# A change to a kernel

A Trainium2 kernel in raw Bass. Each change is traced through the code before it is run; then its result is given, and at the end why.

## The inputs

From the reference program:

~~~python
D_MODEL = 1024
BATCH = 1
SEQ = 128
DEPTH = 2
DEC_BATCH = 1
DEC_SEQ = 128
PAST_LEN = 128
GRID_W = 64
HEAD_DIM = 64
N_MOD = 6
RMS_EPS = 1e-6
N_ATTN_LAYERS = (DEPTH + 1) // 2
N_REC_LAYERS = DEPTH // 2
A_HEADS = D_MODEL // (2 * HEAD_DIM)
A_KV_HEADS = A_HEADS // 4
WINDOW = 128
ROPE_BASE = 10000.0
QBLK = 128
B_HEADS = D_MODEL // (2 * HEAD_DIM)
NA_ROWS = 8
NA_COLS = 16
C_DIM = D_MODEL // 2
C_SHORT = 3
C_EMB = 33
C_FFN = 64
HYENA_MIN_DECAY = math.log(1e-2) / 1.5
HYENA_MAX_DECAY = math.log(1e-2) / 0.3
D_KDIM = 128
D_VDIM = 128
D_HEADS = (D_MODEL // 2) // D_VDIM
D_CHUNK = 32
N_EXPERTS = 64
TOP_K = 8
D_EXPERT = 256
D_SHARED = 256
ROUTE_SCALE = 2.5
MOE_BLK = 128
A_Q = A_HEADS * HEAD_DIM
A_KV = A_KV_HEADS * HEAD_DIM
B_W = B_HEADS * HEAD_DIM
ATTN_SPLITS = (A_Q, A_KV, A_KV, B_W, B_W, B_W)
ATTN_IN = A_Q + 2 * A_KV + 3 * B_W
D_KTOT = D_HEADS * D_KDIM
D_VTOT = D_HEADS * D_VDIM
REC_SPLITS = (3 * C_DIM, D_KTOT, D_KTOT, D_KTOT, D_VTOT, D_VTOT)
~~~

The reference program's inputs, by name, type and shape:

~~~text
x_prompt: float32 [1, 128, 1024]
x_sample: float32 [1, 128, 1024]
cache_a_k: float32 [1, 1, 128, 2, 64]
cache_a_v: float32 [1, 1, 128, 2, 64]
cache_b_k: float32 [1, 1, 128, 8, 64]
cache_b_v: float32 [1, 1, 128, 8, 64]
state_d_fwd: float32 [1, 1, 4, 128, 128]
state_d_bwd: float32 [1, 1, 4, 128, 128]
c: float32 [1, 1024]
c_ctx: float32 [1024]
w_ada: float32 [2, 1024, 6144]
b_ada: float32 [2, 6144]
norm_mix: float32 [2, 1024]
norm_ffn: float32 [2, 1024]
w_in_attn: float32 [1, 1024, 2304]
w_out_attn: float32 [1, 1024, 1024]
sink_a: float32 [1, 8]
rpb_b: float32 [1, 8, 15, 31]
w_in_rec: float32 [1, 1024, 4096]
w_out_rec: float32 [1, 1024, 1024]
conv_w: float32 [1, 3, 1536]
conv_b: float32 [1, 1536]
filt_w1: float32 [1, 33, 64]
filt_b1: float32 [1, 64]
filt_w2: float32 [1, 64, 64]
filt_b2: float32 [1, 64]
filt_w3: float32 [1, 64, 64]
filt_b3: float32 [1, 64]
filt_freq: float32 [1, 64]
filt_w4: float32 [1, 64, 1024]
d_skip: float32 [1, 512]
lb_fwd: float32 [2, 512]
lb_bwd: float32 [2, 512]
norm_d: float32 [1, 128]
w_router: float32 [2, 1024, 64]
router_bias: float32 [2, 64]
w_gate: float32 [2, 64, 1024, 256]
w_up: float32 [2, 64, 1024, 256]
w_down: float32 [2, 64, 256, 1024]
ws_gate: float32 [2, 1024, 256]
ws_up: float32 [2, 1024, 256]
ws_down: float32 [2, 256, 1024]
final_norm: float32 [1024]
~~~

## The kernel

This version passes the check below. Parts that the changes do not touch are left out, as marked.

~~~python
from contextlib import ExitStack
import math
import numpy as np
import concourse.bass as bass
from concourse import mybir
F32 = mybir.dt.float32
BF16 = mybir.dt.bfloat16
I32 = mybir.dt.int32
U8 = mybir.dt.uint8
U32 = mybir.dt.uint32
ALU = mybir.AluOpType
ACT = mybir.ActivationFunctionType
AX = mybir.AxisListType.X
P = 128
D = 1024
KC = D // P
G = 2
NT = 4
# ... lines 19 to 21 left out
EPS = 1e-6
NE, FE = 64, 256
HD = 64
# ... lines 25 to 27 left out
GRID_W, NA_COLS = 64, 16
NHD = 4
# ... lines 30 to 34 left out
BIG = 1e30
# ... lines 36 to 40 left out
V = U // 2
def constants():
# ... lines 43 to 48 stand in the diff
        if back:
            u, x = P - 1 - u, P - 1 - x
        blocks = []
        for m in LEVELS:
            mid = (x // (2 * m)) * 2 * m + m
            blocks.append(np.where((x // m) % 2 == 1, (u >= mid) & (u <= x), (u > x) & (u < mid)))
        blocks.append(u <= x)
        return np.concatenate(blocks, axis=1)
# ... lines 57 to 78 left out
    pos = np.stack([t // GRID_W, t % GRID_W], axis=1)
# ... lines 80 to 82 left out
    cs = np.clip(col - NA_COLS // 2, 0, GRID_W - NA_COLS)
# ... lines 84 to 95 left out
    return (place, np.concatenate(list(out.values()), axis=1).astype(np.float32),
            np.concatenate(masks, axis=1).astype(np.float32))
def trunk_kernel(nc, A, out, place):
    stages = []
# ... lines 100 to 105 left out
    UNITS = [(0, True, hk, 0, 4) for hk in range(2)] + [(0, False, r, 0, 4) for r in range(2)]
    UNITS += [(1, True, hk, b, 2) for hk in range(2) for b in (0, 2)]
    UNITS += [(1, False, r, b, 2) for r in range(2) for b in (0, 2)]
    NU = len(UNITS)
# ... lines 110 to 122 left out
    for l in range(2):
        if l == 1:
            stages += [("hTmix1", 4)] + [(("gate", i, 1), 1) for i in range(8)]
            stages += [("proj1", 16), ("hyena", 6)]
            for g in range(G):
                stages += [(f"glaT{g}", 3)] + [(("E", g, n), 1) for n in range(8)]
                for lev in range(8):
                    stages += [(("S", g, lev), 1)]
                    stages += [(("E", g, 8 + 2 * lev + n), 1) for n in range(2)] if lev < 4 else []
# ... lines 132 to 143 stand in the diff
            return ctx.enter_context(nc.sbuf_tensor(name, shape, dt))
        def sem(name):
            return ctx.enter_context(nc.semaphore(name))
        ncst = max(b for _, b in place.values())
        cst = sb("cst", [P, ncst])
        lmask = sb("lmask", [P, 8 * P], U8)
        x = sb("x", [P, G, D])
        xn = sb("xn", [P, G, D])
        hT = sb("hT", [P, KC, G * P])
# ... lines 153 to 156 left out
        wk = big[:, 20480:32768]
        cvec = sb("cvec", [P, G, KC])
        csg = sb("csg", [P, G, KC])
        cT = sb("cT", [P, KC, ROWS])
        mod = sb("mod", [P, 2, 4, KC, G])
        gain = sb("gain", [P, 4, KC])
        bmod = sb("bmod", [P, 2, 4, KC])
        wr = sb("wr", [P, KC, NE])
# ... lines 165 to 168 left out
        gx = sb("gx", [P, G, NU_E])
        rkg = sb("rkg", [P, G, NU_E, 4], BF16)
        cnt = sb("cnt", [P, NE])
        top = sb("top", [P, 8])
        onehot = sb("onehot", [P, 2, G, 2, CAP], BF16)
        back = sb("back", [P, G * P], BF16)
        sl = sb("sl", [P, 2])
        eint = sb("eint", [P, NX], I32)
# ... lines 177 to 183 stand in the diff
        banks = [ctx.enter_context(nc.psum_tensor(f"bank{i}", [P, 512], F32)) for i in range(8)]
        def cs(name, a=0, n=None):
            lo, hi = place[name]
            return cst[:, lo + a:(lo + a + n if n is not None else hi)]
        ident = cs("ident")
# ... lines 189 to 192 left out
        first4 = wk[:, 8192:12288].rearrange("p (c n) -> p c n", c=KC)
# ... lines 194 to 198 left out
        pbuf = wk[:, 5760:6784].rearrange("p (a n) -> p a n", a=2)
        pTbuf = wk[:, 6784:7808].rearrange("p (a n) -> p a n", a=2)
# ... lines 201 to 206 stand in the diff
        shf = wk[:, 6144:8192].rearrange("p (b a n) -> p b a n", b=2, a=2)
        hyt = wk[:, 8192:10240].rearrange("p (g a n) -> p g a n", g=G, a=2)
        hyp = wk[:, 6144:6656]
        spec = sb("spec", [P, 3, 512])
# ... lines 211 to 219 left out
        E = wk[:, 0:8192].rearrange("p (r h l t) -> p r h l t", r=2, h=NHD, l=8)
# ... lines 221 to 224 left out
        QK = hT[:, :, :].rearrange("p (b a h) t -> p b a (h t)", b=2, a=2)
# ... lines 226 to 228 left out
        hg = wk[:, 7168:7168 + 2 * KC * P].rearrange("p (b c t) -> p b c t", b=2, c=KC)
# ... lines 230 to 234 left out
        pick = wk[:, 11712:12096].rearrange("p (r k e) -> p r k e", r=NX, k=3)
        pe1 = wk[:, 12096:12224].rearrange("p (r e) -> p r e", r=NX)
# ... lines 237 to 242 stand in the diff
        fng = wk[:, 2048:3072]
        mm_done = sem("mm_done")
        ev_done = sem("ev_done")
        cst0_in, cst_in = sem("cst0_in"), sem("cst_in")
        x_in = sem("x_in")
# ... lines 248 to 262 left out
        dve_step, act_step, pool_step = sem("dve_step"), sem("act_step"), sem("pool_step")
        c_sig, c_ready = sem("c_sig"), sem("c_ready")
# ... lines 265 to 270 stand in the diff
        sh_gu, sh_sg, sh_h, sh_y = (sem(f"sh_{k}") for k in ("gu", "sg", "h", "y"))
# ... lines 272 to 279 left out
        OV = [{k: sem(f"over{l}_{k}") for k in ("in", "gu", "sg", "step", "h", "y", "add")} for l in range(2)]
# ... lines 281 to 297 left out
        T = {k: n for n, k in enumerate(sequence)}
        order = [w_cols[name, l][i] for name, l, i in sequence]
        tile_job = []
        for name, l, i in sequence:
            if name == "ada":
                tile_job += [J["ada", i, l]]
# ... lines 304 to 310 stand in the diff
        def slot(n):
            if SLOT[n] == 3:
                return first4
            return wring[:, SLOT[n], :].rearrange("p (c n) -> p c n", c=KC)[:, :, 0:order[n].shape[2]]
        def tile_ready(eng, n):
            eng.wait_ge(wt_in[SLOT[n]], 16 * (USE[n] + 1))
        MB = [[banks[(J[f"pos{l}"] + 1 + i) % 8] for i in range(8)] for l in range(2)]
# ... lines 318 to 324 left out
        def fill(pe, j):
            if j >= 8:
                pe.wait_ge(ev_done, j - 7)
            return banks[j % 8]
        def take(eng, j):
            eng.wait_ge(mm_done, j + 1)
            if j:
                eng.wait_ge(ev_done, j)
            return banks[j % 8]
        def drained(eng, j):
            eng.wait_ge(ev_done, j + 1)
        def decayed(eng, lev, which, parts):
# ... lines 337 to 339 left out
            dst = QK[:, lev % 2, which, :].rearrange("p (h t) -> p h t", h=NHD)
            for src, r, k in parts:
                ins = eng.tensor_tensor(par(dst, k), par(glaT[:, src], k), par(E[:, r, :, lev - 1, :], k), ALU.mult)
# ... lines 343 to 345 left out
        def _(sp):
            sp.dma_start(cvec[:, 0, :], A["c_ctx"].rearrange("(p c) -> p c", c=KC)).then_inc(cvec_in, 16)
            sp.dma_start(cvec[:, 1, :], A["c"].rearrange("a (p c) -> (a p) c", c=KC)).then_inc(cvec_in, 16)
            def load_tiles(a, b, early=()):
                for n in range(a, b):
                    if BEFORE[n] is not None and BEFORE[n] not in early:
                        sp.wait_ge(mm_done, tile_job[BEFORE[n]] + 1)
                    sp.dma_start(slot(n), order[n]).then_inc(wt_in[SLOT[n]], 16)
                    if n == 0:
                        sp.dma_start(cst[:, 0:early_cst], A["cst"][:, 0:early_cst]).then_inc(cst0_in, 16)
                    if n == 1:
                        sp.dma_start(x[:, 0, :], A["x_prompt"][0]).then_inc(x_in, 16)
                        sp.dma_start(x[:, 1, :], A["x_sample"][0]).then_inc(x_in, 16)
                    if n == 4:
                        sp.dma_start(cst[:, early_cst:], A["cst"][:, early_cst:]).then_inc(cst_in, 16)
            def load_gate_up(k, wg, wu, s):
                for i, w in enumerate((wg, wu)):
                    sp.dma_start(gu_slot[k][:, i], w.rearrange("(p c) f -> p c f", c=KC)).then_inc(s, 16)
            def load_down(k, wd, s):
                sp.dma_start(d_slot[k], wd.rearrange("(p c) n -> p c n", c=2)).then_inc(s, 16)
            def of(w, l, e):
                return A[w][l, bass.ds(e, 1)].rearrange("a k n -> (a k) n") if not isinstance(e, int) else A[w][l, e]
# ... lines 368 to 374 stand in the diff
                for e in (1, 2, 3, 0):
                    if e == 0:
                        sp.wait_ge(sh_gu, l + 1)
                    load_gate_up(e, of("w_gate", l, e), of("w_up", l, e), gu_in[l][e])
                    if e == 0:
                        sp.wait_ge(sh_y, l + 1)
                    load_down(e, of("w_down", l, e), d_in[l][e])
                def load_pair(p, j, ids):
                    sp.wait_ge(gu_done, l * NP + p - 1)
                    for q in range(2):
                        load_gate_up(2 * j + q, of("w_gate", l, ids[q]), of("w_up", l, ids[q]), gu_in[l][2 * j + q])
                    sp.wait_ge(y_filled, 2 * (l * NP + p - 1))
# ... lines 387 to 391 left out
                sp.wait_ge(res_ready, l + 1)
                load_pair(NP - 1, 0, [sp.value_load(eint[0:1, r:r + 1], min_val=0, max_val=NE - 1) for r in range(NX)])
                sp.wait_ge(flag_ready, l + 1)
                ov = OV[l]
                with sp.If(sp.value_load(flagi[0:1, 0:1], min_val=0, max_val=1) > 0):
                    sp.wait_ge(gu_done, (l + 1) * NP)
                    sp.wait_ge(y_filled, 2 * (l + 1) * NP)
                    with sp.Fori(0, NE) as e:
                        sp.wait_ge(ov["y"], 4 * e)
                        load_gate_up(0, of("w_gate", l, e), of("w_up", l, e), ov["in"])
                        load_down(0, of("w_down", l, e), ov["in"])
                    sp.wait_ge(ov["y"], 4 * NE)
# ... lines 404 to 410 stand in the diff
                return src.unsqueeze(0).to_broadcast([P, n])
            pool.memset(cT[:, :, :], 0.0).then_inc(c_ready, 1)
            pool.memset(bkeep, 0.0).then_inc(row_zero, 1)
            for i, (w, l) in enumerate([("norm_mix", 0), ("norm_mix", 1), ("norm_ffn", 0), ("norm_ffn", 1)]):
                pool.dma_start(gain[:, i, :], A[w][l].rearrange("(p c) -> p c", c=KC)).then_inc(gain_in, 16)
            for l in range(2):
                for i, v in enumerate((0, 1, 3, 4)):
                    pool.dma_start(bmod[:, l, i, :], A["b_ada"][l, v * D:(v + 1) * D].rearrange("(p c) -> p c", c=KC)).then_inc(gain_in, 16)
# ... lines 419 to 438 left out
            pool.dma_start(wr[:, :, :], A["w_router"][0].rearrange("(p c) e -> p c e", c=KC)).then_inc(wr_in, 16)
            for h in range(8):
                for r in range(2):
                    src = bass.AP(A["rpb_b"].tensor, (h * 15 + 7 - r) * 31 + 15 - (GRID_W - 1), [[1, GRID_W], [31, 2], [1, GRID_W]])
                    pool.dma_start(nab_in[64 * r:64 * r + 64, h, :].rearrange("p (a k) -> p a k", a=2), src).then_inc(att_in, 16)
# ... lines 444 to 446 left out
            pool.dma_start(cv_b, A["cache_b_v"][0, 0].rearrange("t h d -> t (h d)")).then_inc(att_in, 16)
# ... lines 448 to 454 stand in the diff
            pool.dma_start(lb1[:, 0:512], row(A["lb_fwd"][1], 512)).then_inc(gla_in, 16)
# ... lines 456 to 460 left out
            for g in range(G):
                for b in range(3):
                    if n == 0:
                        drained(pool, J["proj1"] + 5)
# ... lines 465 to 473 left out
            def keys(g):
                for lev in range(1, 8):
                    if lev in (1, 5):
                        drained(pool, J["E", g, 7 if lev == 1 else 15])
                    if lev >= 3:
                        pool.wait_ge(mm_done, J["S", g, lev - 2] + 1)
                    decayed(pool, lev, 1, ((1, 0, 0), (2, 1, 1))).then_inc(k_ready, 1)
            keys(0)
            for r, o in enumerate(("new_d_fwd", "new_d_bwd")):
                drained(pool, J["tailS"] + r)
                pool.dma_start(out[o][0, 0].rearrange("h k v -> k h v"),
# ... lines 485 to 491 stand in the diff
                pool.dma_start(out[o][0], fin[:, g, :]).then_inc(y_out, 16)
            pool.wait_ge(kv_out, 64)
            pool.wait_ge(st_out, 32)
# ... lines 495 to 510 stand in the diff
                for g in range(G):
                    bk = fill(pe, j + g)
                    for c in range(KC):
                        mm = pe.matmul(bk[:, 0:w.shape[2]], hT[:, c, g * P:(g + 1) * P], w[:, c, :],
                                       start=(c == 0), stop=(c == KC - 1))
                    mm.then_inc(mm_done, 1)
            def project(stage, l, name, last_stage):
                drained(pe, last_stage)
                for i in range(len(w_cols[name, l])):
                    project_tile(J[stage] + 2 * i, T[name, l, i])
# ... lines 521 to 678 left out
            def gla(g):
# ... lines 680 to 723 left out
                mm.then_inc(mm_done, 1)
                if g == 0:
                    for r in range(2):
                        pe.matmul(fill(pe, J["tailE"] + r)[:, :], cs("tail", r * P, P), pr[:, CF + r * 512:CF + r * 512 + 512],
                                  start=True, stop=True).then_inc(mm_done, 1)
                    for r in range(2):
                        pe.wait_ge(ko_ready, r + 1)
                        bk = fill(pe, J["tailS"] + r)
                        for h in range(NHD):
# ... lines 733 to 746 stand in the diff
                        bk = fill(pe, J[f"tok{l}"] + 2 * g + half)
                        for i in range(4):
                            mm = pe.transpose(bk[:, i * P:(i + 1) * P], hT[:, 4 * half + i, g * P:(g + 1) * P], ident)
                        mm.then_inc(mm_done, 1)
            def positions(l):
                pe.wait_ge(mask_ready, l + 1)
                bk = fill(pe, J[f"pos{l}"])
                before, ones = cs("tail", P, P), cs("ones")
# ... lines 755 to 758 left out
                pe.matmul(bk[:, 2 * NE:3 * NE], ones, sel[:, 1, :], start=False, stop=True).then_inc(mm_done, 1)
            def dense_half(w2, bk):
                for f in range(2):
                    for c in range(KC):
                        w = w2[:, c, :].rearrange("p (j f) -> p f j", f=2)[:, f, :]
                        mm = pe.matmul(bk[:, f * 256:(f + 1) * 256], w, hT[:, c, :], start=(c == 0), stop=(c == KC - 1))
                return mm
            def dense_down(wd, outs, done, each):
                for i in range(4):
                    g, half = i // 2, i % 2
                    for f in range(2):
                        mm = pe.matmul(outs[i][:, :], hbd[:, f * 256 + g * P:f * 256 + (g + 1) * P],
                                       wd[:, f, half * 512:(half + 1) * 512], start=(f == 0), stop=(each and f == 1))
# ... lines 772 to 778 stand in the diff
                dense_half(gu_slot[0][:, 1], MB[l][2]).then_inc(sh_gu, 1)
            def shared_down(l):
                pe.wait_ge(sh_h, l + 1)
                pe.wait_ge(d_in[l][0], 16)
                pe.wait_ge(ev_done, J[f"pos{l}"] + 1)
                dense_down(d_slot[0], ACC[l], sh_y, False)
            def experts(l):
# ... lines 786 to 864 left out
                with pe.If(pe.value_load(flagi[0:1, 0:1], min_val=0, max_val=1) > 0):
                    pe.wait_ge(acc_read, l + 1)
                    with pe.Fori(0, NE) as e:
# ... lines 868 to 872 left out
                        pe.wait_ge(ov["add"], 4 * e)
                        dense_down(d_slot[0], ACC[l], ov["y"], True)
            for l in range(2):
                if l == 0:
                    before_attention()
                    attention()
                    ready = lambda g: drained(pe, AJ["v", NU - 1])
                else:
                    transposes("hTmix1", xn, lambda g: pe.wait_ge(xn_ready, 4 + g + 1))
                    kept_gates()
                    project("proj1", 1, "in", J["hTmix1"] + 3)
                    hyena()
                    gla(0)
# ... lines 886 to 894 stand in the diff
                experts(l)
        @block.scalar
        def _(act):
            steps = [0]
            def link(ins):
                steps[0] += 1
                ins.then_inc(act_step, 1)
# ... lines 902 to 930 stand in the diff
            def oT(l):
                for g in range(G):
                    for half in range(2):
                        j = J[f"oT{l}"] + 2 * g + half
                        bk = take(act, j)
                        act.activation(hT[:, 4 * half:4 * half + 4, g * P:(g + 1) * P],
                                       bk[:, :].rearrange("p (c t) -> p c t", c=4), ACT.Copy).then_inc(ev_done, 1)
            def softmaxes():
                for kind, u in ATT:
# ... lines 940 to 950 left out
                    for i in range(n):
                        a = act.activation(pbuf[:, u % 2, i * w:(i + 1) * w], bk[:, i * w:(i + 1) * w], ACT.Exp,
                                           bias=s[:, 1, i:i + 1], accum_out=s[:, 2, i:i + 1])
# ... lines 954 to 974 left out
            def gla(g):
# ... lines 976 to 978 left out
                for n in range(16):
                    i, r, h = n // 8, n // 4 % 2, n % 4
                    bk = take(act, J["E", g, n])
                    act.activation(E[:, r, h, 4 * i:4 * i + 4, :].rearrange("p l t -> p (l t)"), bk[:, :],
                                   ACT.Exp).then_inc(ev_done, 1)
                if g == 0:
                    for r in range(2):
                        bk = take(act, J["tailE"] + r)
                        act.activation(QK[:, 1, r, :], bk[:, :], ACT.Exp).then_inc(ev_done, 1)
                    for r in range(2):
# ... lines 989 to 997 stand in the diff
            def tokens(l):
                for n in range(4):
                    act.wait_ge(mm_done, J[f"tok{l}"] + n + 1)
                    bk = banks[(J[f"tok{l}"] + n) % 8]
                    act.activation(xb[:, n // 2, 0, 4 * (n % 2):4 * (n % 2) + 4, :].rearrange("p c t -> p (c t)"), bk[:, :],
                                   ACT.Copy).then_inc(split_ready, 1)
            def dense_sigmoid(s, bk):
                act.activation(sgd, bk[:, :], ACT.Sigmoid).then_inc(s, 1)
            def experts(l):
# ... lines 1007 to 1010 left out
                def half_a(p, b):
                    after(act, hga_filled, base + p + 1)
                    act.activation(hg[:, b, 0:4, :], tb[:, :].rearrange("p (c t) -> p c t", c=4), ACT.Copy).then_inc(hga_ev, 1)
# ... lines 1014 to 1016 left out
                def top_parts(p):
                    after(act, sl_ready, base + p + 1)
                    for half in range(2):
                        after(act, y_filled, 2 * (base + p) + half + 1)
                        act.activation(ysp[:, 0, half * 512:(half + 1) * 512], yb[half][:, :], ACT.Copy,
                                       scale=sl[:, 1:2]).then_inc(y1_ready, 1)
# ... lines 1023 to 1048 left out
            act.wait_ge(cvec_in, 32)
            act.activation(csg[:, :, :], cvec[:, :, :], ACT.Sigmoid).then_inc(c_sig, 1)
# ... lines 1051 to 1057 stand in the diff
                            act.wait_ge(farg_ready, i + 1)
                            act.activation(fact[:, 3, :], fact[:, 0, :], ACT.Sin).then_inc(hf_ready, 1)
                        elif kind == "spec":
                            copy_job(J["spec", i, 0], spec[:, i, :])
                        elif kind == "in" and i == 0:
                            for g in range(G):
                                bk = take(act, J["in", 0, 0] + g)
                                act.activation(proj[:, g, 0:512].rearrange("p (h k d) -> p k h d", k=2, d=HD),
                                               bk[:, :].rearrange("p (k h d) -> p k h d", k=2, d=HD), ACT.Copy).then_inc(ev_done, 1)
# ... lines 1067 to 1071 left out
                else:
# ... lines 1073 to 1077 left out
                    gla(0)
                    act.wait_ge(st_out, 32)
# ... lines 1080 to 1088 stand in the diff
            sumsq(9)
        @block.vector
        def _(dve):
            steps = [0]
            def link(ins):
                steps[0] += 1
                ins.then_inc(dve_step, 1)
                dve.wait_ge(dve_step, steps[0])
            def norm(n):
# ... lines 1098 to 1104 stand in the diff
                    dve.tensor_scalar(xn[:, g, :], x[:, g, :], st[:, 4 + g:5 + g], None, ALU.mult).then_inc(xn_ready, 1)
                else:
# ... lines 1107 to 1112 stand in the diff
            def ada_gate(i, l):
                bk = take(dve, J["gate", i, l])
                half, g = i // 2 % 2, i % 2
                c = slice(half * 512, (half + 1) * 512)
                if l == 0:
                    dve.wait_ge(brow_in, 32)
                    dve.tensor_tensor(gates[:, g, i // 4, c], bk[:, :], brow[i // 4][:, c], ALU.add).then_inc(ev_done, 1)
                else:
                    dve.tensor_copy(gates[:, g, i // 4, c], bk[:, :]).then_inc(ev_done, 1)
            def ada_mod(i, l):
                j = J["mod", i, l]
                for h in range(2):
                    bk = take(dve, j + h)
                    src = bk[:, :].rearrange("p (c q r) -> p c r q", c=4, q=NT)[:, :, 0:G, :]
                    dve.tensor_reduce(mod[:, l, i, 4 * h:4 * h + 4, :], src, AX, ALU.add).then_inc(ev_done, 1)
                dve.wait_ge(gain_in, 16 * 12)
                drained(dve, j + 1)
# ... lines 1130 to 1132 left out
                if i % 2:
# ... lines 1134 to 1136 left out
                    dve.sem_inc(mod_ready, 1)
            def before_attention():
                for kind, i in PRE:
                    if kind == "ada":
                        ada_tile(i)
                    else:
                        ada_mod(i, 0)
# ... lines 1144 to 1149 stand in the diff
                    elif kind == "gate":
                        ada_gate(i, 0)
                    elif kind == "mod":
                        ada_mod(i, 0)
                    elif kind == "filt":
                        filter_layer(i)
                    elif kind == "filtw":
# ... lines 1157 to 1208 left out
            def attention():
# ... lines 1210 to 1236 left out
                def values(u):
                    g, is_a, half, b0, n = UNITS[u]
                    bk = take(dve, AJ["v", u])
                    dst = xn[:, g, 0:512].rearrange("p (k b d) -> p k b d", k=2, d=HD)[:, half, b0:b0 + n, :] if is_a else \
# ... lines 1241 to 1243 left out
                for kind, u in ATT:
                    if kind == "s":
                        scores(u)
                    elif kind == "t":
                        bk = take(dve, AJ["t", u])
                        if u >= 2:
                            dve.wait_ge(mm_done, AJ["v", u - 2] + 1)
                        dve.tensor_copy(pTbuf[:, u % 2, :], bk[:, :]).then_inc(ev_done, 1)
# ... lines 1252 to 1254 left out
                    elif kind == "mod":
                        ada_mod(u, 1)
                    elif kind == "keep":
                        dve.wait_ge(bkeep_in, 64)
                        bk = take(dve, J["keep", u, 1])
                        r = slice(2 * ROWS * u, 2 * ROWS * (u + 1))
# ... lines 1261 to 1276 stand in the diff
                    ins = dve.max(out=best[:, g, :], in_=bi[:, g, :])
                link(ins)
                for g in range(G):
                    ins = dve.match_replace(out=sel[:, g, :], in_to_replace=best[:, g, :], in_values=bi[:, g, :], imm_value=-BIG)
                link(ins)
# ... lines 1282 to 1287 left out
                for g in range(G):
                    ins = dve.tensor_scalar(gx[:, g, 0:NE], gx[:, g, 0:NE], st[:, 12 + g:13 + g], 2.5, ALU.mult, ALU.mult)
# ... lines 1290 to 1301 left out
                link(dve.scalar_tensor_tensor(out=key, in0=key, scalar=1001.0, in1=cs("slot", 0, 3 * NE), op0=ALU.mult, op1=ALU.subtract))
# ... lines 1303 to 1318 left out
                link(dve.tensor_tensor(prod[:, :, 0, :], pe1, cs("slot", 0, NE).unsqueeze(1).to_broadcast([P, NX, NE]), ALU.mult))
# ... lines 1320 to 1322 left out
                link(dve.tensor_copy(rkg[:, :, :, 0], cs("tok").unsqueeze(2).to_broadcast([P, G, NU_E])))
# ... lines 1324 to 1345 left out
            def experts(l):
# ... lines 1347 to 1349 left out
                    dve.tensor_tensor(onehot[:, b], cs("slot", 0, CAP).unsqueeze(1).unsqueeze(1).to_broadcast([P, G, 2, CAP]),
                                      s1[:, :, bass.ds(e, 2)].unsqueeze(3).to_broadcast([P, G, 2, CAP]), ALU.is_equal).then_inc(oh_ready, 1)
# ... lines 1352 to 1360 left out
                def turned(p):
# ... lines 1362 to 1364 left out
                    for q in range(2):
                        r = slice(CAP * q, CAP * (q + 1))
                        a = 256 + 4 * q
                        ins = dve.tensor_scalar(sl[r, 1:2], tb[r, a + 1:a + 2], tb[r, a + 2:a + 3], tb[r, a + 3:a + 4], ALU.add, ALU.add)
                    ins.then_inc(sl_ready, 1)
                def low_parts(p):
# ... lines 1371 to 1375 left out
                    dve.tensor_scalar(back[:, :], cs("slot"), sl[:, 0:1], None, ALU.is_equal)
                    for half in range(2):
                        h = slice(half * 512, (half + 1) * 512)
                        after(dve, y2_ready, 2 * (base + p) + half + 1)
                        ins = dve.tensor_tensor(ysp[:, 2, h], rem[:, h], ysp[:, 1, h], ALU.subtract)
# ... lines 1381 to 1407 left out
                for g in range(G):
                    for half in range(2):
                        h = slice(half * 512, (half + 1) * 512)
                        tmp = xn[:, g, h]
                        ins = dve.tensor_tensor(tmp, acc[2 * g + half][:, :], gates[:, g, 1, h], ALU.mult)
# ... lines 1413 to 1420 left out
            def overflow(l):
                ov = OV[l]
                dve.wait_ge(flag_ready, l + 1)
                with dve.If(dve.value_load(flagi[0:1, 0:1], min_val=0, max_val=1) > 0):
# ... lines 1425 to 1445 left out
                    with dve.Fori(0, NE) as e:
                        dense_hidden(ov["sg"], e + 1, ov["step"], 5 * e + n + 1, ov["h"], MB[l][0], MB[l][1])
                        for i in range(4):
                            g, half = i // 2, i % 2
                            h = slice(half * 512, (half + 1) * 512)
                            tmp = xn[:, 0, 512:1024]
# ... lines 1452 to 1513 left out
            def gla(g):
# ... lines 1515 to 1537 left out
                if g == 1:
                    dve.wait_ge(mm_done, J["S", 1, 7] + 1)
                    for r in range(2):
                        ins = dve.tensor_tensor(QK[:, 0, r, :].rearrange("p (h t) -> p h t", h=NHD), glaT[:, 0],
# ... lines 1542 to 1555 left out
                dve.tensor_scalar(ms, ms, 1.0 / P, EPS, ALU.mult, ALU.add).then_inc(oss_ready, 1)
# ... lines 1557 to 1565 left out
            for g in range(G):
                dve.tensor_tensor(cT[:, :, g], cvec[:, g, :], csg[:, g, :], ALU.mult).then_inc(c_ready, 1)
            for l in range(2):
                if l == 0:
                    before_attention()
                    rope()
                    attention()
# ... lines 1573 to 1586 stand in the diff
                experts(l)
            norm(8)
            norm(9)
# ... lines 1590 to 1615 left out
~~~

## The check

Each version is built for the chip and then run in the instruction-level simulator with its race detector on. The run must end, and the outputs must be finite and agree with the reference within bounds. A version can fail by a data race, a semaphore race, a deadlock, NaN or inf, wrong values, a read of memory that it has not written, or a refusal by the build. The simulator fills memory that was never written with NaN and refuses most reads of bytes that still belong to an earlier tile. The race detector takes semaphore waits and drains, with what follows from them, as order. Queue order serves between TensorE's matmuls and transposes, except in the row-tile case below; on another engine it does not order a compute instruction's write after an earlier compute instruction's read, whatever the distance. It also counts as data races, when nothing orders them, two engines on one PSUM bank and 32-partition quadrant, reads included; two matmuls from different row tiles of one tiling mode into one bank and quadrant; and two Pool instructions in which different Q7 cores both read or both write the same 16 partitions, the cores being counted from each operand's start partition. A wait on an engine's compute instruction covers its earlier compute instructions. Most reads of SBUF or PSUM bytes last written under another tensor's name are refused, padding included.

## Change 1, to the kernel above

~~~diff
--- before.py
+++ after.py
@@ -43,6 +43,7 @@
     t = np.arange(P)
     out = {}
     out["ident"] = np.eye(P)
+    out["pair"] = (t % NE)[:, None] == np.arange(NE)[None, :]
     out["fold"] = (t % ROWS)[:, None] == np.arange(ROWS)[None, :]
     def exponents(back):
         u, x = t[:, None], t[None, :]
@@ -132,12 +133,15 @@
                 stages += [(f"glaO{g}", 1)]
                 if g == 0:
                     stages += [("tailE", 2), ("tailS", 2)]
-        stages += [(f"oT{l}", 4), (f"out{l}", 4), (f"hTffn{l}", 4), (f"route{l}", 2), (f"tok{l}", 4), (f"pos{l}", 1)]
+        stages += [(f"oT{l}", 4), (f"outA{l}", 3), (f"hA{l}", 2), (f"outB{l}", 1)]
+        stages += [(("route", 0, l), 1), (f"hB{l}", 2), (("route", 1, l), 1), (f"rsum{l}", 2), (f"tok{l}", 4), (f"pos{l}", 1)]
     J, n_jobs = {}, 0
     for name, n in stages:
         J[name] = n_jobs
         n_jobs += n
     AJ = {(kind, u): J[kind, u, 1] for kind, u in ATT}
+    OUT = [(0, 0), (1, 0), (0, 1), (1, 1)]
+    OJ = [[J[f"outA{l}"], J[f"outA{l}"] + 1, J[f"outA{l}"] + 2, J[f"outB{l}"]] for l in range(2)]
     ctx = ExitStack()
     with ctx:
         def sb(name, shape, dt=F32):
@@ -177,7 +181,6 @@
         flagi = sb("flagi", [P, 1], I32)
         st = sb("st", [P, 32])
         sink = sb("sink", [P, 8])
-        att_st = sb("att_st", [P, NU, 6, 4])
         fsm = sb("fsm", [64, 4])
         nd = sb("nd", [P, P])
         gsave = sb("gsave", [P, 512])
@@ -201,6 +204,7 @@
         ck_a, cv_a = wk[:, 7808:7936], wk[:, 7936:8064]
         ck_b, cv_b = wk[:, 8064:8576], wk[:, 8576:9088]
         nab = wk[:, 9088:10112].rearrange("p (h k) -> p h k", h=8)
+        att_st = wk[:, 11264:11264 + NU * 24].rearrange("p (u k n) -> p u k n", u=NU, k=6)
         nab_in = wk[:, 10240:11264].rearrange("p (h k) -> p h k", h=8)
         PQA, PQB, SQA, SQR, SQB, PKB, SKB, CKB, PKA, SKA, CKA = 0, 4, 8, 12, 16, 20, 24, 28, 32, 33, 34
         convw = wk[:, 0:6144].rearrange("p (a n) -> p a n", a=4)
@@ -237,6 +241,7 @@
         split = xn
         prod = xn[:, 1, 0:2 * NX * NE].rearrange("p (r g e) -> p r g e", r=NX, g=G)
         rem = xn[:, 0, :]
+        lt = wk[:, 7168:7168 + G * P].rearrange("p (g t) -> p g t", g=G)
         hbd = wk[:, 9984:10496]
         sgd = wk[:, 10496:11008]
         fin = wk[:, 0:2048].rearrange("p (g n) -> p g n", g=G)
@@ -265,6 +270,7 @@
         mod_ready, row_zero, selg_ready = sem("mod_ready"), sem("row_zero"), sem("selg_ready")
         ssq_ready, ms_ready, rt_ready = sem("ssq_ready"), sem("ms_ready"), sem("rt_ready")
         xn_ready, x_ready = sem("xn_ready"), sem("x_ready")
+        xa_ready, half_ready, h2_ready = sem("xa_ready"), sem("half_ready"), sem("h2_ready")
         rot_ready, nab_ready = sem("rot_ready"), sem("nab_ready")
         negm_ready, exp_ready, o_ready = sem("negm_ready"), sem("exp_ready"), sem("o_ready")
         split_ready, tok_ready, mask_ready = sem("split_ready"), sem("tok_ready"), sem("mask_ready")
@@ -304,7 +310,7 @@
             elif name == "in":
                 tile_job += [J["proj1"] + 2 * i + 1 if l else J["in", i, 0] + 1]
             else:
-                tile_job += [J[f"out{l}"] + 2 * i + 1]
+                tile_job += [OJ[l][2 + i]]
         SLOT = [0, 1, 2, 3] + [(n - 4) % 3 for n in range(4, len(order))]
         USE = [SLOT[:n].count(SLOT[n]) for n in range(len(order))]
         BEFORE = [max([m for m in range(n) if SLOT[m] == SLOT[n]], default=None) for n in range(len(order))]
@@ -368,7 +374,7 @@
             for l in range(2):
                 load_tiles(T["in", 1, 3] if l else 0, T["out", l, 1] + 1)
                 sp.wait_ge(mm_done, tile_job[T["out", l, 1]] + 1)
-                sp.wait_ge(x_ready, 2 * l + 1)
+                sp.wait_ge(xa_ready, 3 * (l + 1))
                 sp.wait_ge(kv_out, 64)
                 load_gate_up(0, A["ws_gate"][l], A["ws_up"][l], gu_in[l][0])
                 load_down(0, A["ws_down"][l], d_in[l][0])
@@ -404,7 +410,7 @@
                 if l == 0:
                     sp.wait_ge(gu_done, (l + 1) * NP)
                     load_tiles(T["in", 1, 0], T["in", 1, 3], early=range(T["in", 1, 0]))
-                    sp.wait_ge(x_ready, 2)
+                    sp.wait_ge(x_ready, 1)
         @block.gpsimd
         def _(pool):
             def row(src, n):
@@ -448,7 +454,7 @@
             drained(pool, J["in", 4, 0] + 1)
             for o, lo, n in (("new_a_k", KA, 128), ("new_a_v", VA, 128), ("new_b_k", KB, 512), ("new_b_v", VB, 512)):
                 pool.dma_start(out[o][0, 0].rearrange("t h d -> t (h d)"), proj[:, 0, lo:lo + n]).then_inc(kv_out, 16)
-            pool.wait_ge(x_ready, 2)
+            pool.wait_ge(x_ready, 1)
             pool.dma_start(wr[:, :, :], A["w_router"][1].rearrange("(p c) e -> p c e", c=KC)).then_inc(wr_in, 16)
             pool.dma_start(lb0[:, 0:512], row(A["lb_fwd"][0], 512)).then_inc(gla_in, 16)
             pool.dma_start(lb0[:, 512:1024], row(A["lb_bwd"][0], 512)).then_inc(gla_in, 16)
@@ -485,7 +491,7 @@
                                QK[:, 0, r, :].rearrange("p (h v) -> p h v", h=NHD)).then_inc(st_out, 16)
             pool.wait_ge(st_out, 32)
             keys(1)
-            pool.wait_ge(x_ready, 4)
+            pool.wait_ge(x_ready, 2)
             pool.dma_start(fng, row(A["final_norm"], D)).then_inc(fn_in, 16)
             for g, o in enumerate(("y_prompt", "y_sample")):
                 pool.wait_ge(xn_ready, 9 + g)
@@ -495,16 +501,28 @@
             pool.wait_ge(y_out, 32)
         @block.tensor
         def _(pe):
+            def turn_group(j0, v, g):
+                for half in range(2):
+                    bk = fill(pe, j0 + half)
+                    for i in range(4):
+                        mm = pe.transpose(bk[:, i * P:(i + 1) * P], v[:, g, :].rearrange("p (k c) -> p c k", c=KC)[:, 4 * half + i, :], ident)
+                    mm.then_inc(mm_done, 1)
             def transposes(stage, src, ready):
                 for g in range(G):
                     ready(g)
-                    for half in range(2):
-                        j = J[stage] + 2 * g + half
-                        bk = fill(pe, j)
-                        for i in range(4):
-                            v = src[:, g, :].rearrange("p (k c) -> p c k", c=KC)[:, 4 * half + i, :]
-                            mm = pe.transpose(bk[:, i * P:(i + 1) * P], v, ident)
-                        mm.then_inc(mm_done, 1)
+                    turn_group(J[stage] + 2 * g, src, g)
+            def project_out(l):
+                drained(pe, J[f"oT{l}"] + 3)
+                for k, (half, g) in enumerate(OUT):
+                    if k == 3:
+                        pe.wait_ge(xn_ready, 4 * l + 3)
+                        turn_group(J[f"hA{l}"], xn, 0)
+                    tile_ready(pe, T["out", l, half])
+                    bk = fill(pe, OJ[l][k])
+                    for c in range(KC):
+                        mm = pe.matmul(bk[:, :], hT[:, c, g * P:(g + 1) * P], slot(T["out", l, half])[:, c, :],
+                                       start=(c == 0), stop=(c == KC - 1))
+                    mm.then_inc(mm_done, 1)
             def project_tile(j, n):
                 tile_ready(pe, n)
                 w = slot(n)
@@ -733,14 +751,19 @@
                             c = slice(h * P, (h + 1) * P)
                             mm = pe.matmul(bk[:, c], pr[:, r * 512 + h * P:r * 512 + (h + 1) * P], v[:, c], start=True, stop=True)
                         mm.then_inc(mm_done, 1)
-            def route(l):
-                drained(pe, J[f"hTffn{l}"] + 3)
+            def route(g, l):
+                drained(pe, (J[f"hA{l}"], J[f"hB{l}"])[g] + 1)
                 pe.wait_ge(wr_in, 16 * (l + 1))
-                for g in range(G):
-                    bk = fill(pe, J[f"route{l}"] + g)
-                    for c in range(KC):
-                        mm = pe.matmul(bk[:, 0:NE], hT[:, c, g * P:(g + 1) * P], wr[:, c, :], start=(c == 0), stop=(c == KC - 1))
-                    mm.then_inc(mm_done, 1)
+                bk = fill(pe, J["route", g, l])
+                for c in range(KC):
+                    h = NE * (c % 2)
+                    mm = pe.matmul(bk[h:h + NE, 0:P], wr[:, c, :], hT[:, c, g * P:(g + 1) * P], start=(c < 2), stop=(c >= KC - 2))
+                mm.then_inc(mm_done, 1)
+            def route_sums(l):
+                for g in range(G):
+                    drained(pe, J["route", g, l])
+                    bk = fill(pe, J[f"rsum{l}"] + g)
+                    pe.matmul(bk[:, 0:NE], lt[:, g, :], cs("pair"), start=True, stop=True).then_inc(mm_done, 1)
             def tokens(l):
                 for g in range(G):
                     for half in range(2):
@@ -772,7 +795,7 @@
                     if each or i == 3:
                         mm.then_inc(done, 1)
             def shared_gate_up(l):
-                drained(pe, J[f"route{l}"] + 1)
+                drained(pe, J[f"rsum{l}"] + 1)
                 pe.wait_ge(gu_in[l][0], 32)
                 dense_half(gu_slot[0][:, 0], MB[l][1])
                 positions(l)
@@ -886,9 +909,12 @@
                     gla(1)
                     ready = lambda g: pe.wait_ge(o_ready, g + 1)
                 transposes(f"oT{l}", xn, ready)
-                project(f"out{l}", l, "out", J[f"oT{l}"] + 3)
-                transposes(f"hTffn{l}", xn, lambda g: pe.wait_ge(xn_ready, 4 * l + 2 + g + 1))
-                route(l)
+                project_out(l)
+                route(0, l)
+                pe.wait_ge(xn_ready, 4 * l + 4)
+                turn_group(J[f"hB{l}"], xn, 1)
+                route(1, l)
+                route_sums(l)
                 tokens(l)
                 shared_gate_up(l)
                 shared_down(l)
@@ -902,29 +928,39 @@
                 act.wait_ge(act_step, steps[0])
             def sumsq(n):
                 g = n % 2
-                act.wait_ge(x_ready, n // 2) if n >= 2 else act.wait_ge(x_in, 32)
                 if n >= 8:
-                    dst = fin[:, g, :]
+                    act.wait_ge(x_ready, 2)
+                elif n in (2, 6):
+                    act.wait_ge(xa_ready, 3 * (n // 4) + 1)
+                elif n >= 4:
+                    act.wait_ge(x_ready, n // 4)
                 else:
-                    dst = xn[:, g, :]
-                if 2 <= n < 8:
-                    stage = ["", "out0", "hTffn0", "out1"][n // 2]
-                    act.wait_ge(mm_done, J[stage] + 4)
+                    act.wait_ge(x_in, 32)
+                dst = fin[:, g, :] if n >= 8 else xn[:, g, :]
+                if n in (2, 6):
+                    act.wait_ge(mm_done, J[f"oT{n // 4}"] + 4)
+                elif n in (4, 5):
+                    act.wait_ge(mm_done, J["hB0"] + 2)
                 act.activation(dst, x[:, g, :], ACT.Square, accum_out=st[:, 2 * g:2 * g + 1]).then_inc(ssq_ready, 1)
+                root(n)
+            def root(n):
+                g = n % 2
                 act.wait_ge(ms_ready, n + 1)
                 act.activation(st[:, 2 * g + 1:2 * g + 2], st[:, 2 * g:2 * g + 1], ACT.Sqrt).then_inc(rt_ready, 1)
-            def to_hT(stage, l, which):
+            def sumsq_half(l, half):
+                act.wait_ge(xa_ready, 3 * l + 2 + half)
+                c = slice(half * 512, half * 512 + 512)
+                act.activation(xn[:, 1, c], x[:, 1, c], ACT.Square,
+                               accum_out=(st[:, 14:15], st[:, 2:3])[half]).then_inc((half_ready, ssq_ready)[half], 1)
+            def to_hT(j0, l, which, g, n_h2):
                 act.wait_ge(mod_ready, 2 * l + which + 1)
-                for g in range(G):
-                    for half in range(2):
-                        j = J[stage] + 2 * g + half
-                        bk = take(act, j)
-                        for i in range(4):
-                            c = 4 * half + i
-                            a = act.activation(hT[:, c, g * P:(g + 1) * P], bk[:, i * P:(i + 1) * P], ACT.Identity,
-                                               bias=mod[:, l, 2 * which, c, g:g + 1],
-                                               scale=mod[:, l, 2 * which + 1, c, g:g + 1])
-                        a.then_inc(ev_done, 1)
+                bk = take(act, j0)
+                for c in range(4):
+                    a = act.activation(hT[:, c, g * P:(g + 1) * P], bk[:, c * P:(c + 1) * P], ACT.Identity,
+                                       bias=mod[:, l, 2 * which, c, g:g + 1], scale=mod[:, l, 2 * which + 1, c, g:g + 1])
+                a.then_inc(ev_done, 1)
+                act.wait_ge(h2_ready, n_h2)
+                act.sem_inc(ev_done, 1)
             def copy_job(j, dst, n=512):
                 bk = take(act, j)
                 act.activation(dst, bk[:, 0:n], ACT.Copy).then_inc(ev_done, 1)
@@ -989,9 +1025,12 @@
                         copy_job(J["tailS"] + r, QK[:, 0, r, :])
                 act.wait_ge(oss_ready, g + 1)
                 act.activation(st[:, 8 + 4 * g:12 + 4 * g], st[:, 16 + 4 * g:20 + 4 * g], ACT.Sqrt).then_inc(oms_ready, 1)
-            def route(l):
-                for g in range(G):
-                    bk = take(act, J[f"route{l}"] + g)
+            def route(g, l):
+                bk = take(act, J["route", g, l])
+                act.activation(lt[:, g, :], bk[:, 0:P], ACT.Copy).then_inc(ev_done, 1)
+            def route_sums(l):
+                for g in range(G):
+                    bk = take(act, J[f"rsum{l}"] + g)
                     if l:
                         act.wait_ge(tok_ready, 4)
                     act.activation(rt[:, g, 0, :], bk[:, 0:NE], ACT.Sigmoid).then_inc(ev_done, 1)
@@ -1051,7 +1090,8 @@
             for l in range(2):
                 sumsq(4 * l)
                 sumsq(4 * l + 1)
-                to_hT(f"hTmix{l}", l, 0)
+                for g in range(G):
+                    to_hT(J[f"hTmix{l}"] + 2 * g, l, 0, g, 4 * l + g + 1)
                 if l == 0:
                     for kind, i in MID:
                         if kind == "filt":
@@ -1080,9 +1120,15 @@
                     gla(1)
                 oT(l)
                 sumsq(4 * l + 2)
-                sumsq(4 * l + 3)
-                to_hT(f"hTffn{l}", l, 1)
-                route(l)
+                sumsq_half(l, 0)
+                to_hT(J[f"hA{l}"], l, 1, 0, 4 * l + 3)
+                route(0, l)
+                sumsq_half(l, 1)
+                root(4 * l + 3)
+                act.activation(st[:, 15:16], st[:, 3:4], ACT.Sigmoid)
+                to_hT(J[f"hB{l}"], l, 1, 1, 4 * l + 4)
+                route(1, l)
+                route_sums(l)
                 tokens(l)
                 experts(l)
             sumsq(8)
@@ -1098,7 +1144,10 @@
                 g = n % 2
                 s = st[:, 2 * g:2 * g + 1]
                 dve.wait_ge(ssq_ready, n + 1)
-                dve.tensor_scalar(s, s, 1.0 / D, EPS, ALU.mult, ALU.add).then_inc(ms_ready, 1)
+                if n in (3, 7):
+                    dve.scalar_tensor_tensor(out=s, in0=s, scalar=1.0 / D, in1=st[:, 14:15], op0=ALU.mult, op1=ALU.add).then_inc(ms_ready, 1)
+                else:
+                    dve.tensor_scalar(s, s, 1.0 / D, EPS, ALU.mult, ALU.add).then_inc(ms_ready, 1)
                 dve.wait_ge(rt_ready, n + 1)
                 link(dve.reciprocal(st[:, 4 + g:5 + g], st[:, 2 * g + 1:2 * g + 2]))
                 if n < 8:
@@ -1107,6 +1156,14 @@
                     dve.wait_ge(fn_in, 16)
                     dve.scalar_tensor_tensor(out=fin[:, g, :], in0=x[:, g, :], scalar=st[:, 4 + g:5 + g], in1=fng,
                                              op0=ALU.mult, op1=ALU.mult).then_inc(xn_ready, 1)
+            def to_hT(j, l, which, g):
+                dve.wait_ge(mm_done, j + 1)
+                bk = banks[j % 8]
+                for i in range(4):
+                    c = 4 + i
+                    ins = dve.tensor_scalar(hT[:, c, g * P:(g + 1) * P], bk[:, i * P:(i + 1) * P], mod[:, l, 2 * which + 1, c, g:g + 1],
+                                            mod[:, l, 2 * which, c, g:g + 1], ALU.mult, ALU.add)
+                ins.then_inc(h2_ready, 1)
             def ada_tile(i):
                 bk = take(dve, J["ada", i, 0])
                 dve.tensor_copy(ab[i // 2 % 2][:, i % 2 * 512:i % 2 * 512 + 512], bk[:, :]).then_inc(ev_done, 1)
@@ -1144,6 +1201,8 @@
                     if kind == "mod" and i == 0:
                         norm(0)
                         norm(1)
+                for g in range(G):
+                    to_hT(J["hTmix0"] + 2 * g + 1, 0, 0, g)
                 for kind, i in MID:
                     if kind == "ada":
                         ada_tile(i)
@@ -1261,16 +1320,29 @@
                         dve.tensor_tensor(gsave[r, :], bk[r, :], bkeep[r, :], ALU.add).then_inc(ev_done, 1)
             def add_out(l):
                 drained(dve, J["gate", 7, l])
-                for i in range(4):
-                    bk = take(dve, J[f"out{l}"] + i)
-                    g, c = i % 2, slice((i // 2) * 512, (i // 2) * 512 + 512)
-                    tmp = wk[:, i * 512:(i + 1) * 512]
+                for k, (half, g) in enumerate(OUT):
+                    if k == 3:
+                        to_hT(J[f"hA{l}"] + 1, l, 1, 0)
+                    bk = take(dve, OJ[l][k])
+                    c = slice(half * 512, half * 512 + 512)
+                    tmp = wk[:, k * 512:(k + 1) * 512]
                     dve.tensor_tensor(tmp, bk[:, :], gates[:, g, 0, c], ALU.mult).then_inc(ev_done, 1)
-                    drained(dve, J[f"out{l}"] + i)
-                    link(dve.tensor_tensor(x[:, g, c], x[:, g, c], tmp, ALU.add))
-                dve.sem_inc(x_ready, 1)
+                    drained(dve, OJ[l][k])
+                    ins = dve.tensor_tensor(x[:, g, c], x[:, g, c], tmp, ALU.add)
+                    if k == 0:
+                        link(ins)
+                        continue
+                    ins.then_inc(xa_ready, 1)
+                    dve.wait_ge(xa_ready, 3 * l + k)
+                    if k == 1:
+                        norm(4 * l + 2)
+                    if k == 2:
+                        dve.wait_ge(half_ready, l + 1)
+                        link(dve.tensor_scalar(st[:, 14:15], st[:, 14:15], 1.0 / D, EPS, ALU.mult, ALU.add))
+                norm(4 * l + 3)
+                to_hT(J[f"hB{l}"] + 1, l, 1, 1)
             def top8(l):
-                drained(dve, J[f"route{l}"] + 1)
+                drained(dve, J[f"rsum{l}"] + 1)
                 sc, bi, best = rt[:, :, 0, :], rt[:, :, 1, :], st[:, 16:32].rearrange("p (g n) -> p g n", g=G)
                 link(dve.tensor_tensor(bi, sc, rbias[:, l, :].unsqueeze(1).to_broadcast([P, G, NE]), ALU.add))
                 for g in range(G):
@@ -1573,14 +1645,14 @@
                 else:
                     norm(4)
                     norm(5)
+                    for g in range(G):
+                        to_hT(J["hTmix1"] + 2 * g + 1, 1, 0, g)
                     kept_gates()
                     hyena()
                     gla_gates()
                     gla(0)
                     gla(1)
                 add_out(l)
-                norm(4 * l + 2)
-                norm(4 * l + 3)
                 top8(l)
                 tokens(l)
                 positions(l)
~~~

### Trace

1. The hunks in diff order:
 - constants: a new `pair`, [128, 64], placed before `fold`.
 - stages: per layer `outA` 3, `hA` 2, `outB` 1, route0 1, `hB` 2, route1 1, `rsum` 2, then `tok` and `pos`. `OUT` and `OJ` are new.
 - `att_st` becomes a view, `wk[:, 11264:11552]` (NU=12, 288 columns). `lt` becomes `wk[:, 7168:7424]`.
 - new semaphores `xa_ready`, `half_ready`, `h2_ready`; `tile_job` goes through `OJ`.
 - SP and Pool: `x_ready` thresholds are halved, and `xa_ready` is waited for at 3(l+1).
 - PE: `turn_group`, `project_out`, `route(g, l)` transposed into two partition halves, `route_sums`.
 - ACT: `sumsq`, `root`, `sumsq_half`, `to_hT` for half of each group, route copies, a Sigmoid on `st[:, 15:16]`.
 - DVE: `norm` with `st[:, 14:15]`, its own `to_hT`, an interleaved `add_out`.

2. Job numbering. Does evacuation follow job order? `take` needs `ev_done >= j`. With outA at a, a layer has jobs a, a+1, a+2 (out k=0..2), a+3, a+4 (hA), a+5 (out k=3), a+6 (route0), a+7, a+8 (hB), a+9 (route1), a+10, a+11 (rsum). PE issues k=0,1,2, the hA group, k=3, route0, hB, route1, sums: the same order. `OJ[l][3]` is a+5, and `tile_job` gives `OJ[l][2+i]`: for half 0 that is k=2, for half 1 k=3. OUT is (half, g) = (0,0), (1,0), (0,1), (1,1), so k=2 is the last user of half 0 and k=3 of half 1. The indices agree.

3. Deadlock in `add_out`. DVE at k=1 increments `xa_ready` to 3l+1 and enters `norm(4l+2)`. ACT's `sumsq` for n=2 waits for `xa_ready` 1 and for `mm_done` through oT, both reachable. Then `ms_ready` 3, `rt_ready` 3 and `xn_ready` 3 follow, and PE proceeds to hA. DVE at k=2 raises `xa_ready` to 3l+2, on which `sumsq_half(l, 0)` waits; its `half_ready` l+1 frees DVE. At k=3 DVE waits only for `mm_done` of hA's second job, then takes a+5, whose `ev_done` needs both hA increments. ACT gives the first from its activation and the second after `h2_ready`. No cycle. `h2_ready` runs 1, 2 (hTmix0), 3 (hA0), 4 (hB0), 5, 6, 7, 8, equal to 4l+g+1, 4l+3 and 4l+4. `x_ready` now rises once per layer in the printed part's scheme; the increment in the expert code lies in lines left out.

4. `ev_done` from `act.sem_inc`. Can it arrive before the activation's own increment? ACT does not wait for that activation, only for `h2_ready`, before `act.sem_inc(ev_done, 1)`. The Trainium skill (PSUM) warns that an increment on a sequencer-only instruction is not a completion signal. A `drained` on the second job asks for both increments, so it is safe. `fill(j0+8)` asks for j0+1, which the second increment alone could give. The check's rule that a wait on an engine's compute instruction covers its earlier compute instructions may cover this only if the increment is taken as one. It remains possible, not certain.

5. hT overwrites. hA writes columns 0:128 of hT while k=3 reads columns 128:256; k=0 and k=1, the readers of 0:128, precede hA on PE, and both writers wait for hA's `mm_done`. hB's writers wait for `mm_done` behind k=3. `tokens` follows `route(1)`, which waits for hB to be drained. Closed.

6. Route matmul. Stationary `wr[:, c, :]` is 128x64, moving is 128x128, output goes to partitions 0:64 for even c and 64:128 for odd c. All 128 contraction rows are used, so there is only one row tile; the two outputs are different column tiles and different quadrants. `start=(c < 2)` starts each half once, and zero regions are per quadrant. `lt[p, t]` is fully written for 128 partitions, and `pair` adds rows e and 64+e, giving [token, expert]. Values agree with the old form.

7. `lt` at 7168:7424 overlaps `pTbuf` (6784:7808) in layer 0, `E` (0:8192) in layer 1 and `hg`. PE's reads of `pTbuf` precede oT, E's consumers feed S matmuls before oT, and `hg` comes after the sums. ACT waits for the route job's `mm_done`. `att_st` overlaps `first4`; that ada tile's matmul precedes attention. Other views of those columns may sit in lines left out; those shown do not clash.

8. xn and split sums. `sumsq_half` writes `xn[:, 1, c]` after ACT has waited for oT's last job. x halves of g=1 are complete at k=2 and k=3, matching `3 * l + 2 + half`. DVE scales `st[:, 14:15]`, links, then adds the second sum: (s0/D + EPS) + s1/D. Columns 14 and 15 are also in layer 1's `st[:, 12:16]`, whose use precedes `o_ready`, oT and the new writes. Closed.

9. The added ACT instruction and its neighbours. The order is
 `root(4 * l + 3)`
 `act.activation(st[:, 15:16], st[:, 3:4], ACT.Sigmoid)`
 With n = 3, g = 1, `root` ends in `act.activation(st[:, 3:4], st[:, 2:3], ACT.Sqrt).then_inc(rt_ready, 1)`. The Sigmoid therefore reads the column that the Sqrt directly in front of it writes. Is there a wait between? `root` waits for `ms_ready` before the Sqrt, not after. Nothing on ACT waits for `rt_ready`; only DVE does. `link`, which would wait on `act_step`, is not used here. The next ACT waits, `mod_ready` and `take`, come after the Sigmoid.

10. Does queue order close it? The check gives queue order only between TensorE instructions as a service and takes waits and drains as order. The Trainium skill (VectorE) says that a same-engine read after a write is not made safe by issue order, and names a ScalarE accumulator output read stale by the next operation's `scale` operand. A distance argument is not available: the two are adjacent. The result in column 15 is unused, so values would not suffer, but the read and the write of `st[:, 3:4]` are still unordered. It happens in layer 0, on every schedule.

11. Is the same shape elsewhere? DVE's `to_hT` reads `mod` that DVE wrote; `ada_mod` ends in lines left out and a `sem_inc`, so nothing is claimed. DVE's k=0 add is linked, and k=1..3 wait on `xa_ready`. `norm` waits for `rt_ready` between its writes and links the reciprocal.

12. Weighing: the Sigmoid that follows the Sqrt on `st[:, 3:4]` has no order at all and is certain in the first layer. The early `ev_done` increment is only possible. Counts, values and waits otherwise hold. The forecast is a data race on ACT between the write and the read of `st[:, 3:4]`.

Verdict before the run: it fails with a data race (chance of passing: 17 in 100).

### Result

The version failed with a data race.

~~~text
RaceCondition: Single-core race (core 0)
READ(st) without proper synchronization with prior op WRITE(st) which is Activation instruction #93, but this READ is only synchronized with Activation instructions through #92.
Prior Instruction I-4110 : ACT Activation wait:S[ms_ready]>=4 out=[dt.float32@st_set+3:[[32, 128], [1, 1]]] in=[dt.float32@st_set+2:[[32, 128], [1, 1]], 0, 1, 0] func=ActivationFunctionType.Sqrt  update:S[rt_ready]++1
Current Instruction I-4111 : ACT Activation out=[dt.float32@st_set+15:[[32, 128], [1, 1]]] in=[dt.float32@st_set+3:[[32, 128], [1, 1]], 0, 1, 0] func=ActivationFunctionType.Sigmoid 
~~~

## Trying a fix

Steps 9 and 10 found it: Activation #93, I-4110, writes `st` column 3; I-4111 reads it, synchronized only through #92. A wait on `rt_ready` at 4 * l + 4 supplies completion. Step 4's `sem_inc` likewise needs its activation's completion, so `drained(act, j0)` goes before it.

~~~diff
--- before.py
+++ after.py
@@ -960,4 +960,5 @@
                                        bias=mod[:, l, 2 * which, c, g:g + 1], scale=mod[:, l, 2 * which + 1, c, g:g + 1])
                 a.then_inc(ev_done, 1)
+                drained(act, j0)
                 act.wait_ge(h2_ready, n_h2)
                 act.sem_inc(ev_done, 1)
@@ -1126,4 +1127,5 @@
                 sumsq_half(l, 1)
                 root(4 * l + 3)
+                act.wait_ge(rt_ready, 4 * l + 4)
                 act.activation(st[:, 15:16], st[:, 3:4], ACT.Sigmoid)
                 to_hT(J[f"hB{l}"], l, 1, 1, 4 * l + 4)
~~~

`root(n)` raises `rt_ready` to n + 1, so n = 4 * l + 3 gives 4 and 8, and no later increment precedes the wait. `take(act, j0)` leaves `ev_done` at j0, the activation makes j0 + 1, and `sem_inc` follows. Both waits need only ACT's own issued work, so no cycle arises, and no space is added. What remains is a second fault hidden by the first, likely in the column reuse of `wk` that left-out lines decide. Chance of passing: 77 in 100.

The patched version passed the check.

The run confirms that the patched version passes; it was not run on a chip. The `rt_ready` wait cures the race and gives up the Sigmoid's freedom to start before the Sqrt completes. Reading `st[:, 2:3]`, which `root` already waits for, would need no new wait. The `drained(act, j0)` hunk was not tested alone, so its need is unproven. The forecast guessed at left-out `wk` lines; no fault showed there.

## Why change 1 failed

The deciding rule is in the check: outside TensorE, queue order does not order a read directly behind the write that it reads; a wait or a drain, or order that follows from one, does. Before the change, the printed reader of the Sqrt's result was the DVE reciprocal in `norm`, which stands behind `dve.wait_ge(rt_ready, n + 1)`.

On a chip the read could be stale, but the outputs would likely not suffer, since no printed line uses the Sigmoid's value in column 15. The instruction likely serves to load an activation table early. A chip run is not run.

The trace in hindsight. Steps 9 and 10 decided it, and they hold. The job numbers, the `h2_ready` sequence 1 to 8, and the 288 columns of `att_st` recount correctly.

Step 4's doubt about `act.sem_inc(ev_done, 1)` overtaking the activation's increment is not settled. The first run stopped on the other fault, and the patched version adds `drained(act, j0)` in the same patch, so no run shows whether the check would have refused the early increment. For a wait for at least a count, such an increment is safe when it is ordered after the wait or after the increments that the wait counted; the added wait supplies the second.

Step 7 rested partly on left-out lines for overlaps in `wk`, and step 3 for the remaining `x_ready` increment, in the expert code. The patched version keeps those layouts and counts and passes, so the check found no fault in them.

To carry over. When an instruction is added on an engine other than TensorE, perhaps only to warm a table, check its source operand against that engine's own earlier writes, first the one directly in front: a read of that result needs a wait or a drain, or order that follows from one, even if the new output is discarded.
